# A change to a kernel

A Trainium2 kernel in Tile. Each change is traced through the code before it is run; then its result is given, and at the end why.

## The inputs

From the reference program:

~~~python
D_MODEL = 1024
BATCH = 1
SEQ = 128
DEPTH = 1
DEC_BATCH = 1
DEC_SEQ = 2048
PAST_LEN = 128
GRID_W = 64
MIX_WIDTH = D_MODEL
A_WIDTH = MIX_WIDTH // 2
B_WIDTH = MIX_WIDTH - A_WIDTH
HEAD_DIM = 64
A_HEADS = A_WIDTH // HEAD_DIM
DECAY_LORA = 64
ICLR_LORA = 64
IN_WIDTH = 4 * A_WIDTH + 4 * B_WIDTH
IN_SPLITS = tuple(int(s) for s in np.cumsum([A_WIDTH] * 4 + [B_WIDTH] * 3))
NORM_EPS = 1e-6
GN_EPS = 64e-5
kernel_name = "bidir_rwkv7_shortconv_hybrid_dit_step"
_drawn_inputs = setup_inputs
def setup_inputs(seed: int = 0) -> dict:
    key = jax.random.key(seed)
    ks = jax.random.split(key, 32)
    f32 = jnp.float32
    L = DEPTH
    def nrm(k, shape, s):
        return jax.random.normal(k, shape, f32) * s
    return {
        "x_prompt": nrm(ks[0], (BATCH, SEQ, D_MODEL), 1.0),
        "x_sample": nrm(ks[1], (DEC_BATCH, DEC_SEQ, D_MODEL), 1.0),
        "c": nrm(ks[2], (DEC_BATCH, D_MODEL), 1.0),
        "state_wkv": nrm(ks[3], (DEC_BATCH, DEPTH, 2, A_HEADS, HEAD_DIM, HEAD_DIM), 0.5),
        "c_ctx": nrm(ks[4], (D_MODEL,), 1.0),
        "w_ada": nrm(ks[5], (L, D_MODEL, 3 * D_MODEL), 0.5 * D_MODEL ** -0.5),
        "b_ada": nrm(ks[6], (L, 3 * D_MODEL), 0.02),
        "norm_g": 1.0 + nrm(ks[7], (L, D_MODEL), 0.02),
        "w_in": nrm(ks[8], (L, D_MODEL, IN_WIDTH), D_MODEL ** -0.5),
        "shift_mu": jax.random.uniform(ks[9], (L, 3, A_WIDTH), f32),
        "decay_w0": jax.random.uniform(ks[10], (L, 2, A_WIDTH), f32, -4.0, 1.0),
        "decay_down": nrm(ks[11], (L, 2, D_MODEL, DECAY_LORA), D_MODEL ** -0.5),
        "decay_up": nrm(ks[12], (L, 2, DECAY_LORA, A_WIDTH), 0.5 * DECAY_LORA ** -0.5),
        "iclr_bias": nrm(ks[13], (L, 2, A_WIDTH), 0.5),
        "iclr_down": nrm(ks[14], (L, 2, D_MODEL, ICLR_LORA), D_MODEL ** -0.5),
        "iclr_up": nrm(ks[15], (L, 2, ICLR_LORA, A_WIDTH), 0.5 * ICLR_LORA ** -0.5),
        "kk_scale": 0.85 + nrm(ks[16], (L, A_WIDTH), 0.05),
        "ka_scale": 1.0 + nrm(ks[17], (L, A_WIDTH), 0.05),
        "bonus_rk": nrm(ks[18], (L, A_WIDTH), 0.1),
        "gn_w": 1.0 + nrm(ks[19], (L, A_WIDTH), 0.02),
        "gn_b": nrm(ks[20], (L, A_WIDTH), 0.02),
        "conv_w": nrm(ks[21], (L, 3, B_WIDTH), 3.0 ** -0.5),
        "w_out": nrm(ks[22], (L, MIX_WIDTH, D_MODEL), MIX_WIDTH ** -0.5),
        "final_g": 1.0 + nrm(ks[23], (D_MODEL,), 0.02),
    }
def setup_inputs(seed=0):
    import zlib
    import numpy as np
    out = dict(_drawn_inputs(seed))
    spreads = {}
    factors = {'state_wkv': 8.0, 'gn_w': 8.0, 'gn_b': 8.0, 'final_g': 2.904}
    for name, (base, spread) in spreads.items():
        noise = np.random.default_rng([zlib.crc32(name.encode()), seed]).standard_normal(out[name].shape)
        drawn = base * np.exp(spread * noise) if base else spread * noise
        out[name] = __import__('jax').numpy.asarray(drawn.astype(out[name].dtype))
    for name, factor in factors.items():
        out[name] = (out[name] * factor).astype(out[name].dtype)
    return out
~~~

## The kernel

This version passes the check below. Parts that the changes do not touch are left out, as marked.

~~~python
import numpy as np
from contextlib import ExitStack
import concourse.bass as bass
from concourse import mybir
from concourse.masks import make_identity
F32 = mybir.dt.float32
F32R = mybir.dt.float32r
BF16 = mybir.dt.bfloat16
AF = mybir.ActivationFunctionType
ALU = mybir.AluOpType
PSUM = bass.MemoryType.PSUM
DRAM = bass.MemoryType.DRAM
NT = 2176
NCTX = 128
BLK = [(0, 384), (384, 384), (768, 384), (1152, 384), (1536, 384), (1920, 256)]
THIRD = [(0, 1), (2, 3), (4, 5)]
DEC = 0.6065306597126334
V_MU, V_W0, V_IB, V_KK, V_KA, V_RK, V_GW, V_GB, V_CW, V_NG, V_BSH, V_BSC, V_C, V_CC = (
    0, 12, 20, 28, 32, 36, 40, 44, 48, 60, 68, 76, 84, 92)
NV = 100
D_MU1, D_MUH, D_W0H, D_IBH, D_KA2, D_RKQ, D_GWH, D_GBH, D_CWH = 0, 12, 24, 32, 40, 44, 48, 52, 56
ND = 68
OPS = dict(al0=0, rh0=1, ka0=2, be0=3, be1=0, ka1=1, rh1=2, al1=3)
class Ctx:
    pass
class Pool:
    def __init__(self, K, name, side, bufs=1, space=None):
        kw = dict(space=space) if space else {}
        self.cm = K.tc.tile_pool(name=name, bufs=bufs, side=side, reuse_waits="tile", **kw)
        self.tile = self.cm.__enter__().tile
    def close(self):
        self.cm.__exit__(None, None, None)
def phase1(K):
    nc, tc, A, S = K.nc, K.tc, K.A, K.S
    V, G, P, T = nc.vector, nc.gpsimd, nc.scalar, nc.tensor
# ... lines 36 to 44 left out
    idt = cp.tile([128, 128], F32, name="idt")
    make_identity(nc, idt)
    vec = cp.tile([128, NV], F32, name="vec")
    nc.sync.dma_start(vec[:], A["vec"])
    ones = tp.tile([128, 128], F32, tag="pv", name="ones", bufs=1)
    nc.sync.dma_start(ones[:], A["cst"][:, 0:128])
    onr = cp.tile([128, 128], F32R, name="onr")
    V.tensor_copy(onr[:], ones[:])
    onf = cp.tile([128, 128], F32R, name="onf")
    V.tensor_scalar(onf[:], ones[:], 0.0, 1.0, ALU.mult, ALU.add)
    smask = ca.tile([128, 384], BF16, name="smask")
    eps = cp.tile([128, 1], F32, name="eps")
    V.memset(eps[:], 1e-6)
    nln2 = cp.tile([128, 1], F32, name="nln2")
    V.memset(nln2[:], -0.6931471805599453)
    dv = cp.tile([128, ND], F32, name="dv")
    def ts(o, i, s1, s2=None, o0=ALU.mult, o1=ALU.add, eng=V):
        if s2 is None:
            eng.tensor_scalar(o, i, s1, None, o0)
        else:
            eng.tensor_scalar(o, i, s1, s2, o0, o1)
# ... lines 66 to 73 left out
    def vcol(i):
        return vec[:, i:i + 1]
    def dcol(i):
        return dv[:, i:i + 1]
    def load_up():
        raw = ta_.tile([128, 2, 2, 512], F32, tag="x", name="upraw", bufs=1)
        for h in range(2):
            nc.sync.dma_start(raw[h * 64:h * 64 + 64], A["wup"].rearrange("n (d p) c -> p n d c", d=2))
        parts = ca.tile([128, 8, 512], F32R, tag="upx", name="ups")
        hi, lo = [parts[:, i:i + 4].rearrange("p (n d) c -> p n d c", d=2) for i in (0, 4)]
        for n in range(2):
            V.tensor_copy(hi[:, n], raw[:, n])
            V.tensor_tensor(lo[:, n], raw[:, n], hi[:, n].bitcast(F32), ALU.subtract)
            for d in range(2):
                up[n, d] = (hi[:, n, d], lo[:, n, d])
    kept = set()
    def load_w(cb):
        w = wp.tile([128, 2, 8, 128], F32R, tag="w", name=f"w{cb}_{K.u()}", bufs=4)
        if cb in kept:
            nc.sync.dma_start(w[:].bitcast(F32), S["wsp"][cb])
            return w
        raw = wp.tile([128, 8, 128], F32, tag="wr", name=f"wr{cb}_{K.u()}", bufs=2)
        nc.sync.dma_start(raw[:], A["win"][cb])
        P.copy(w[:, 0], raw[:])
        V.tensor_tensor(w[:, 1], raw[:], w[:, 0].bitcast(F32), ALU.subtract)
        nc.sync.dma_start(S["wsp"][cb], w[:].bitcast(F32))
        kept.add(cb)
        return w
    def run(gen):
        for _ in gen:
            pass
    def make_h(j, x):
        t0, n = BLK[j]
        xt, rt = x
        hh = (hr if j in (0, 3) else hl).tile([128, 2, 8, 384], F32R, tag="h", name=f"h{j}")
# ... lines 109 to 120 left out
    def dense(w, hh, n, nm):
        ps = pmm.tile([128, 384], F32, tag="mm", name=f"mm{nm}_{K.u()}")
        products(ps, w, hh, n, range(8))
        return ps
    def products(ps, w, hh, n, ks):
        for k in ks:
            T.matmul(ps[:, :n], w[:, 0, k], hh[:, 0, k, :n], start=k == 0, stop=False)
            T.matmul(ps[:, :n], w[:, 0, k], hh[:, 1, k, :n], start=False, stop=False)
            T.matmul(ps[:, :n], w[:, 1, k], hh[:, 0, k, :n], start=False, stop=k == 7)
    sc = cp.tile([128, 8, 2], F32, name="silu_c")
    th = tp.tile([128, 8, 2], F32, tag="silth", name="silth")
# ... lines 132 to 136 left out
    def load_x(j, pool=ta_, tag="x"):
        t0, n = BLK[j]
        xt = pool.tile([128, 8, 384], F32, tag=tag, name=f"x{j}")
        nc.sync.dma_start(xt[:, :, :n], A["xt"].rearrange("(k p) t -> p k t", p=128)[:, :, t0:t0 + n])
        return xt
    scp = cp.tile([128, 8, 32], F32, name="scp")
    G.memset(scp[:], 0.0)
    V.tensor_copy(scp[:, :, 0:2], sc[:])
    sel = cp.tile([128, 2], F32, name="sel")
    nc.sync.dma_start(sel[:], A["cst"][:, 512:514])
    def mod_rows(ps, wt, ks):
        for i, k in enumerate(ks):
            q = 32 * (k % 4)
            T.matmul(ps[q:q + 32, :], scp[:, k, :], wt[:, i, :], start=k < 4, stop=k >= 4)
    def parts_of(t_, n, nm, eng):
        hi = ta_.tile([128, 384], F32R, tag="hsh", name=f"hsh{nm}", bufs=1)
        lo = ta_.tile([128, 384], F32R, tag="vt", name=f"hsl{nm}", bufs=1)
        P.copy(hi[:, :n], t_[:, :n])
        eng.tensor_tensor(lo[:, :n], t_[:, :n], hi[:, :n].bitcast(F32), ALU.subtract)
        return hi, lo
    def part_sum(o, t_, n, nm, eng=G):
        hi, lo = parts_of(t_, n, nm, eng)
        ps = pax.tile([128, 384], F32, tag="ax", name=f"ps{nm}")
        T.matmul(ps[:, :n], o[:], hi[:, :n], start=True, stop=False)
        T.matmul(ps[:, :n], o[:], lo[:, :n], start=False, stop=True)
        return ps
    def norm(*a):
        run(norm_steps(*a))
        return xb[a[0]]
    def norm_steps(j, xt, eng=G):
        t0, n = BLK[j]
        acc = ta_.tile([128, 384], F32, tag="kk" if j == 1 else "nrm", name=f"ssq{j}", bufs=1)
        P.activation(acc[:, :n], xt[:, 0, :n], AF.Square)
        for k in range(1, 8):
            sq = ta_.tile([128, 384], F32, tag="t", name=f"sqx{j}_{k}", bufs=2)
# ... lines 172 to 175 left out
        ps = part_sum(onf, acc, n, f"q{j}", eng)
# ... lines 177 to 181 left out
    hsl = [hr.tile([128, 8, 512], F32, tag="h", name="wadas0")]
    hsl += [hl.tile([128, 12, 512], F32, tag="h", name=f"wadas{i}") for i in range(1, 3)]
# ... lines 184 to 187 left out
    def first_products(ws, ks):
        n = BLK[0][1]
        if ks[0] == 0:
            psf.extend(pmm.tile([128, 384], F32, tag="mm", name=f"mmf{i}_{K.u()}") for i in range(len(ws)))
        for ps, w in zip(psf[-len(ws):], ws):
            products(ps, w, hs[0], n, ks)
    psm = {}
    for i, b in enumerate((0, 2, 1, 3)):
        pr = pmm.tile([128, 512], F32, tag="mm", name=f"psrow{b}")
# ... lines 197 to 207 left out
        rows = tp.tile([128, 512], F32, tag="pv", name=f"modrow{b}", bufs=1)
        V.tensor_copy(rows[:], pr[:])
        hf = b % 2
        if hf not in psm:
            psm[hf] = pax.tile([128, 8, 2], F32, tag="ax", name=f"psmod{hf}")
        for cb in range(4):
            T.matmul(psm[hf][:, b // 2 * 4 + cb, :], rows[:, cb * 128:(cb + 1) * 128], sel[:], start=True, stop=True)
        if b >= 2:
            gs = cp.tile([128, 4, 2], F32, name=f"gs{hf}")
            sh = cp.tile([128, 4, 2], F32, name=f"sh{hf}")
# ... lines 218 to 233 left out
    NRAW = 2
    rawl = [cp.tile([128, 6, 66], F32, name=f"rawl{i}") for i in range(NRAW)]
    rawc = [cp.tile([128, 130], F32, name=f"rawc{i}") for i in range(1)]
    for t_ in rawl:
        G.memset(t_[:, :, 0:1], 0.0)
        G.memset(t_[:, :, 65:66], 0.0)
    for t_ in rawc:
        G.memset(t_[:, 0:1], 0.0)
        G.memset(t_[:, 129:130], 0.0)
    NPP = 1
    pp = [[ca.tile([128, 6, 65], F32, name=f"pp{d}_{i}") for i in range(NPP)] for d in range(2)]
    for d in range(2):
        for t_ in pp[d]:
            G.memset(t_[:, :, 64 * d:64 * d + 1], 1.0)
    carry = cp.tile([128, 2, 3, 64], F32, name="vcarry")
    cnt = dict(raw=0, rawc=0, pp=0)
    def rot(lst, key):
        i = cnt[key]
        cnt[key] = i + 1
        return lst[i % len(lst)]
    def lat_off(j):
        return 128 if j == 0 else 0
    def shifted(ps, j, mi, g, nm, bufs=2):
        t0, n = BLK[j]
        lo = lat_off(j)
        R = (n - lo) // 64
        rp = rot(rawl, "raw")
        P.copy(rp[:, :R, 1:65], ps[:, lo:n].rearrange("p (r c) -> p r c", c=64))
        q1 = tp.tile([128, 384], F32, tag="q1", name=f"q1{nm}_{K.u()}", bufs=2)
        P.activation(q1[:, :n], ps[:, :n], AF.Identity, scale=dcol(D_MU1 + mi * 4 + g))
        s = tp.tile([128, 384], F32, tag="sh", name=f"sh{nm}_{K.u()}", bufs=2)
# ... lines 265 to 269 left out
        o = ta_.tile([128, 384], F32, tag="or" if nm == "v" else f"o{nm}", name=f"o{nm}_{K.u()}", bufs=bufs)
        V.scalar_tensor_tensor(o[:, :n], s[:, :n], dcol(D_MUH + mi * 4 + g), q1[:, :n], ALU.mult, ALU.add)
        return o
    def spill(name, g, j, t_, nm):
        t0, n = BLK[j]
        dst = S[f"ops{name[2]}"][OPS[name]] if name in OPS else S[name]
        nc.sync.dma_start(dst[g * 128:(g + 1) * 128, t0:t0 + n], t_[:, :n])
    def mixA(g, j, ws, hh, lw, pre):
        t0, n = BLK[j]
        nch = n // 64
        tl = lambda tag, b=1: (tp if tag == "sg" else ta_).tile([128, 384], F32, tag=tag, name=f"{tag}_{g}_{j}_{K.u()}", bufs=b)
# ... lines 281 to 295 left out
        for d in range(2):
            cs = slice(g * 128, g * 128 + 128)
            def lup(which):
                ps = pmm.tile([128, 384], F32, tag="mm", name=f"up{which}_{K.u()}")
                hi, lo = up[which, d]
                x = lw[which * 2 + d]
                T.matmul(ps[:, :n], hi[:, cs], x[:, :n], start=True, stop=False)
                T.matmul(ps[:, :n], lo[:, cs], x[:, :n], start=False, stop=True)
                return ps
# ... lines 305 to 346 left out
    def gateA(g, j, ws, hh, bsum):
        t0, n = BLK[j]
        tl = lambda tag, b=1: (tp if tag == "sg" else ta_).tile([128, 384], F32, tag=tag, name=f"{tag}_{g}_{j}_{K.u()}", bufs=b)
        wv, wg = ws
        vS = shifted(dense(wv, hh, n, "v"), j, 2, g, "v", 1)
        psv = pax.tile([128, 3, 128], F32, tag="ax", name=f"psv{g}_{j}")
        for i in range(n // 128):
            T.transpose(psv[:, i, :], vS[:, i * 128:(i + 1) * 128], idt[:])
        vt = ta_.tile([128, 3, 128], F32, tag="vt", name=f"vt{g}_{j}", bufs=1)
# ... lines 356 to 360 left out
        mn = ta_.tile([128, 3, 2], F32, tag="vmean", name=f"vmean{g}_{j}", bufs=1)
# ... lines 362 to 374 left out
    def convB(g, j, ws, hh):
        t0, n = BLK[j]
        lo = lat_off(j)
        R = (n - lo) // 64
# ... lines 379 to 381 left out
        ct = tp.tile([128, 384], F32, tag="q1", name=f"ct{g}_{j}", bufs=2)
# ... lines 383 to 385 left out
        def taps(o, prev, mid, nxt):
            ts(o, mid, cw[1])
            if prev is not None:
                V.scalar_tensor_tensor(o, prev, cw[0], o, ALU.mult, ALU.add)
            if nxt is not None:
                V.scalar_tensor_tensor(o, nxt, cw[2], o, ALU.mult, ALU.add)
        o = tp.tile([128, 7, 64], F32, tag="ob", name=f"ob{g}_{j}", bufs=2)
# ... lines 393 to 403 left out
        pv = tp.tile([128, 8, 64], F32, tag="pv", name=f"pv{g}_{j}", bufs=1)
# ... lines 405 to 412 left out
        r1 = 1 + R
# ... lines 414 to 421 left out
    def gateB(g, j, ws, hh, conv):
# ... lines 423 to 425 left out
        R = (n - lo) // 64
# ... lines 427 to 429 left out
        sg = tp.tile([128, 384], F32, tag="sg", name=f"sgb{g}_{j}", bufs=2)
# ... lines 431 to 433 left out
        bsv = tp.tile([128, 7, 64], F32, tag="pv", name=f"bsv{g}_{j}", bufs=1)
        dst = S["mixT"][512 + g * 128:640 + g * 128]
# ... lines 436 to 449 left out
    def gate_rows():
        for b in range(2):
            pr = pmm.tile([128, 512], F32, tag="mm", name=f"psgr{b}")
            for k2 in range(4):
                wt = wp.tile([128, 2, 512], F32, tag="wr", name=f"wgate{b}{k2}", bufs=2)
# ... lines 455 to 457 left out
            rows = tp.tile([128, 512], F32, tag="pv", name=f"gaterow{b}", bufs=1)
# ... lines 459 to 461 left out
            pg = pmm.tile([2, 512], F32, tag="mm", name=f"psgate{b}")
            T.matmul(pg[:], sel[:], rows[:], start=True, stop=True)
            gr = tp.tile([2, 512], F32, tag="pv", name=f"gate{b}", bufs=1)
# ... lines 465 to 468 left out
    def lora_down(j, wd, wi, pre):
        n = BLK[j][1]
        nm = j % 2
        lw = [ta_.tile([128, 384], F32R, tag=f"lw{i}_{nm}", name=f"lw{i}_{j}") for i in range(4)]
        for which, (w, fn) in enumerate(((wd, AF.Tanh), (wi, AF.Copy))):
            ps = pre[which] if pre else dense(w, hs[j], n, f"l{which}")
            f = tp.tile([128, 384], F32, tag="q1", name=f"lf{which}_{j}", bufs=2)
# ... lines 476 to 482 left out
    def coming(j, j2):
        yield from norm_steps(j, load_x(j))
        yield from make_h(j, xb[j])
        yield from norm_steps(j2, load_x(j2))
    for t3, js in enumerate(THIRD):
        wd, wi = wlora if t3 == 0 else (load_w(32), load_w(33))
        lws, pre, conv, sums = {}, {}, {}, {}
        more = coming(*THIRD[t3 + 1]) if t3 < 2 else iter(())
        WA, WB = ((4, 0), (8, 12)), ((20, 24), (28, 16))
        early = gate_rows() if t3 == 0 else iter(())
        def prepare(j):
            if j not in hs:
                if t3 == 0:
                    pre[0] = psf[2:]
                    mraw = ta_.tile([128, 384], F32, tag="t", name="smaskraw", bufs=2)
                    nc.sync.dma_start(mraw[:], A["cst"][:, 128:512])
                    V.tensor_copy(smask[:], mraw[:])
                run(make_h(j, xb[j]))
            lws[j] = lora_down(j, wd, wi, psf[:2] if j == 0 else None)
# ... lines 502 to 528 left out
        def partB(g, j, h, wb):
            if h == 0:
                conv[g, j] = convB(g, j, wb, hs[j])
            else:
                gateB(g, j, wb, hs[j], conv.pop((g, j)))
# ... lines 534 to 552 left out
        for _ in early:
# ... lines 554 to 556 left out
def layout(I):
# ... lines 558 to 577 left out
    cst[:, 128:512] = (np.arange(384) % 64 != 0).astype(np.float32)
    return dict(x=x, xt=xt, win=win, wup=wup, wada=wada, vec=vec, cst=cst)
SCR = {}
for _d in range(2):
    SCR[f"ops{_d}"] = (4, 512, NT)
    SCR[f"pc{_d}"] = (512, 34)
SCR.update(vt=(NT, 512), sg=(512, NT), q=(512, NT), mixT=(1024, NT))
NST = 17
MORD = ("Ff", "GgD", "", "Q")
ON_DVE = ""
LA = 3
ORDER_END = ('LbbbL', 'UU', 'U', '', 'BBB', '', '', '', '')
ORDER = ('LbbbL', '', 'U', 'U', 'U', '', 'BBB', '', '')
def phase2(K):
    nc, tc, A, S = K.nc, K.tc, K.A, K.S
    V, G, P, T = nc.vector, nc.gpsimd, nc.scalar, nc.tensor
    D = nc.sync.dma_start
    MF, MG, ME = (0, 1), (0, 1), (2, 3)
    B = Ctx()
    O = Ctx()
    O.scaled = None
    def setup_first():
        O.r0 = Pool(K, "p2r0", "right")
        O.rI = Pool(K, "p2rI", "right")
        O.r1 = Pool(K, "p2r1", "right")
        O.pm = Pool(K, "p2m", "right", 2, PSUM)
        B.msk = O.r0.tile([128, 4, 128], F32, name="msk")
        B.mkg = O.r0.tile([128, 2, 128], F32, name="mkg")
        for i, j in enumerate((0, 2, 4, 5)):
            D(B.msk[:, i], A["msk"][:, j, 0:128])
        for i, j in enumerate((1, 3)):
            D(B.mkg[:, i], A["msk"][:, j, 64:192])
        B.I2 = O.r0.tile([128, 64], F32, name="I2")
        D(B.I2[:], A["i2"])
        B.idt = O.r0.tile([128, 128], F32, name="idt2")
        D(B.idt[:], A["idt"])
        B.hm = O.r0.tile([128, 2], F32, name="hm")
        D(B.hm[:], A["cst"][:, 514:516])
        B.slots = []
        for i in range(2):
            new_slot(O.r0)
        B.bd = ring(O.r1, 2, [128, 8, 128], "bd", zero)
        B.rr = ring(O.r1, 2, [128, 5, 8, 64], "rr", presetR)
    def new_slot(pool):
        i = len(B.slots)
        B.slots.append([tuple(pool.tile([128, 8, w], F32, tag=f"{n}{i}{d}", name=f"{n}{i}{d}", bufs=1) for n, w in (("F", 128), ("GA", 128), ("Q", 64))) for d in range(2)])
    def spare(i, name, dt):
        tags = ["F10", "GA10", "F11", "GA11", "F00", "F01", "GA00", "GA01"]
        if i >= 8:
            return O.rI.tile([128, 1024], dt, tag="ab", name=name, bufs=2)
        return O.r0.tile([128, 1024], dt, tag=tags[i], name=name, bufs=1)
    def setup_rest():
        O.l0 = Pool(K, "p2l0", "left")
        O.l1 = Pool(K, "p2l1", "left")
        O.p2 = Pool(K, "p2s", "left", 2, PSUM)
        O.pS = Pool(K, "p2S", "left", 4, PSUM)
        O.r2 = Pool(K, "p2r2", "right")
        new_slot(O.r2)
        cp = O.l0
        vec = cp.tile([128, 4], F32, name="vec2")
        D(vec[:], A["vec"][:, V_GW:V_GW + 4])
        B.gwh = cp.tile([128, 4], F32, name="gwh")
        V.tensor_scalar(B.gwh[:], vec[:], 0.5, None, ALU.mult)
        B.geps = cp.tile([128, 1], F32, name="geps")
        V.memset(B.geps[:], 64e-5)
        B.pc = cp.tile([64, 2, 8, 34], F32, name="pc")
        for d in range(2):
            D(B.pc[:, d], S[f"pc{d}"].rearrange("(e c) n -> c e n", c=64))
        lt = ring(O.l1, 2, [128, 2, 8, 128], "stl", lambda t_: presetS(vl(t_)))
        rt = ring(O.l1, 2, [128, 2, 2, 8, 64], "str", presetS)
        B.lt, B.rt = lambda: vl(lt()), rt
        B.bu = O.l1.tile([128, 16, 32], F32, name="bu")
        B.zb = O.l1.tile([128, 2, 8, 128], F32, name="zb")
        zero(B.zb)
    def ring(pool, n, shape, name, init=None):
        l = [pool.tile(shape, F32, name=f"{name}{i}") for i in range(n)]
        if init:
            for t_ in l:
                init(t_)
        st = [0]
        def get():
            st[0] += 1
            return l[(st[0] - 1) % n]
        return get
    def copy(k, dst, src, negate=False):
        if negate:
            if k in ON_DVE:
                V.tensor_scalar(dst, src, -1.0, None, ALU.mult)
            else:
                P.activation(dst, src, AF.Copy, scale=-1.0)
        else:
            (V.tensor_copy if k in ON_DVE else P.copy)(dst, src)
    def zero(t_):
        G.memset(t_[:], 0.0)
    i2b = lambda n: B.I2[:].unsqueeze(1).broadcast_to((128, n, 64))
    def presetR(t_):
        V.tensor_copy(t_[:, 2], i2b(8))
    def vl(t_):
        return t_[:].rearrange("p h u (b t) -> p b h u t", b=2)
    def presetS(t_):
        for hd in range(2):
            V.tensor_copy(t_[0:64, 0, hd], B.I2[0:64].unsqueeze(1).broadcast_to((64, 8, 64)))
    def tl(shape, tag, b, pool=None, dt=F32):
        return (pool or O.l0).tile(shape, dt, tag=tag, name=f"{tag}_{K.u()}", bufs=b)
    stages = []
    for p in range(4):
        for b in range(4):
            stages.append([(0, [(p, 2 + 8 * b + u) for u in range(8)], b), (1, [(p, 2 + 8 * (3 - b) + u) for u in range(8)], 3 - b)])
    stages.insert(15, [(d, [(u // 2, u % 2) for u in range(8)], None) for d in range(2)])
    def load(dst, d, k, units, part):
        a, b = part.start, part.stop
        p, c0 = units[0]
        n = len(units)
        src = S[f"ops{d}"][k]
        if p == units[-1][0]:
            D(dst[part], src[p * 128 + a:p * 128 + b, c0 * 64:(c0 + n) * 64].rearrange("p (u t) -> p u t", t=64))
        else:
            src = src[p * 128:(p + n // 2) * 128, 0:128].rearrange("(g p) t -> p g t", p=128)[part]
            for u in range(2):
                D(dst[part].rearrange("p (g u) t -> p u g t", u=2)[:, u], src[:, :, u * 64:u * 64 + 64])
    def load_v(dst, units):
        if units[0][0] == units[-1][0]:
            p, c0 = units[0]
            D(dst.rearrange("t u h v -> t u (h v)"), S["vt"][c0 * 64:(c0 + 8) * 64, p * 128:(p + 1) * 128].rearrange("(u t) c -> t u c", t=64))
        else:
            for u in range(2):
                D(dst.rearrange("t (g u) h v -> t u g (h v)", u=2)[:, u], S["vt"][u * 64:u * 64 + 64, :].rearrange("t (g c) -> t g c", g=4))
    H0, H1, FULL = slice(0, 64), slice(64, 128), slice(0, 128)
    def make_bd(t_, src):
        copy("b", t_[0:64, :, 64:128], src[0:64])
        copy("c", t_[64:128, :, 0:64], src[64:128])
    def load_stk(t_, g, k, us):
        units = g.units[us]
        p, c0 = units[0]
        src = S[f"ops{g.d}"][k]
        n = 4 if p == units[-1][0] else 2
        for i in range(4 // n):
            dst = t_[0:64, 1, :, us.start + n * i:us.start + n * (i + 1)]
            x = src[(p + i) * 128:(p + i + 1) * 128, c0 * 64:(c0 + n) * 64]
            if t_ is g.rt:
                D(dst.rearrange("c h u t -> c h (u t)"), x.rearrange("(h c) t -> c h t", h=2))
            else:
                for hd in range(2):
                    D(dst[:, hd], x[hd * 64:hd * 64 + 64].rearrange("c (u t) -> c u t", t=64))
    def half(g, n):
        h = n if g.d == 0 else 1 - n
        return slice(h * 4, h * 4 + 4)
    def partL(s):
        st = Ctx()
        st.g = []
        for gi, (d, units, blk) in enumerate(stages[s]):
            g = Ctx()
            st.g.append(g)
            g.d, g.units, g.blk = d, units, blk
            g.rr = B.rr()
            if blk is None:
                for i, k in ((0, 0), (1, 1), (3, 2), (4, 3)):
                    load(g.rr[:, i], d, k, units, FULL)
            else:
                p, c0 = units[0]
                src = S[f"ops{d}"][:, p * 128:(p + 1) * 128, c0 * 64:(c0 + 8) * 64]
                for i, k in ((0, 0), (3, 2)):
                    D(g.rr[:, i:i + 2].rearrange("p k u t -> p k (u t)"), src[k:k + 2].rearrange("k p t -> p k t"))
        return st
    def partM(s, st):
        at = S["at"][s]
        for gi, g in enumerate(st.g):
            d = g.d
            rr = g.rr
            pb, qb = B.bd(), B.bd()
            make_bd(pb, rr[:, 0])
            make_bd(qb, rr[:, 4])
            g.F, g.GA, q = B.slots[s % LA][gi]
            g.Q = q[:].rearrange("p (k u) t -> p k (u t)", u=2)
            def transposes():
                pq = O.pm.tile([128, 4, 128], F32, tag="m", name=f"psQ{s}_{gi}")
                for k in range(4):
                    T.transpose(pq[:, k, :], rr[:, 4, 2 * k:2 * k + 2, :].rearrange("p u t -> p (u t)"), B.idt[:])
                copy("q", g.Q, pq[:])
            def product(h, dst, w, x, mask, nm):
                ps = O.pm.tile([128, 4, 128], F32, tag="m", name=f"ps{nm}{s}_{gi}_{h}")
                for i in range(4):
                    u = h * 4 + i
                    T.matmul(ps[:, i, :].rearrange("p (a b) -> p a b", b=64), w[:, u, :], x[:, :, u, :], start=True, stop=True)
                V.tensor_tensor(dst[:, h * 4:h * 4 + 4, :], ps[:], mask.unsqueeze(1).broadcast_to((128, 4, 128)), ALU.mult)
            def blocks():
                dg = tl([128, 8, 32], "dg", 1, O.rI)
                P.activation(dg[:], g.GA[:, :, 64:96], AF.Identity, scale=B.hm[:, 0:1])
                V.scalar_tensor_tensor(dg[:], g.GA[:, :, 96:128], B.hm[:, 1:2], dg[:], ALU.mult, ALU.add)
                nc.scalar.dma_start(at[gi * 8:gi * 8 + 8].rearrange("u s b j i -> (s b j) u i"), dg[:])
            F = lambda h: product(h, g.F, pb, rr[:, 2:4], B.msk[:, MF[d]], "F")
            GA = lambda h: product(h, g.GA, qb, rr[:, 1::-1], B.mkg[:, MG[d]], "G")
            ops = dict(Q=transposes, F=lambda: F(0), f=lambda: F(1), G=lambda: GA(0), g=lambda: GA(1), D=blocks)
            for piece in MORD:
                for c in piece:
                    ops[c]()
                yield
    def partI(s, st):
        at = S["at"][s]
        ab = tl([128, 32, 32], "ab", 2, O.rI)
        for h in range(2):
            D(ab[h * 64:h * 64 + 64].rearrange("p j i -> p (j i)"), at.rearrange("u s b j i -> (u s b) (j i)"))
        zt = tl([128, 16, 32], "zt", 2, O.rI)
        zf = zt[:].rearrange("p a b -> p (a b)")
        tmp = tl([128, 512], "ztmp", 1, O.rI)
        dg = tl([128, 16], "dgp", 1, O.rI)
        G.memset(zt[:], 0.0)
        for h in range(2):
            G.memset(zf[h * 64:(h + 1) * 64, h:512:34], 1.0)
        G.tensor_copy(dg[:], ab[:].rearrange("p j i -> p (j i)")[:, 1:1024:66])
        G.tensor_scalar(zf[0:64, 1:512:34], dg[0:64], -1.0, None, ALU.mult)
        tv = tmp[:].rearrange("p (j m) -> p j m", m=16)
        G.tensor_tensor(tv, ab[:, :, 0:32:2], dg[:].unsqueeze(1).broadcast_to((128, 32, 16)), ALU.mult)
        G.tensor_tensor(ab[:, :, 1:32:2], ab[:, :, 1:32:2], tv, ALU.subtract)
        for m in range(15):
            j, kn, n = 2 * m, m + 1, 30 - 2 * m
            tv = tmp[:, :kn * 2 * n].rearrange("p (q r i) -> p q r i", r=2, i=n)
            G.tensor_tensor(tv, ab[:, j:j + 2, j + 2:32].unsqueeze(1).broadcast_to((128, kn, 2, n)),
                            zt[:, :kn, j:j + 2].unsqueeze(3).broadcast_to((128, kn, 2, n)), ALU.mult)
            for r in range(2):
                G.tensor_tensor(zt[:, :kn, j + 2:32], zt[:, :kn, j + 2:32], tv[:, :, r], ALU.subtract)
        G.dma_start(S["zt"][s].rearrange("h u s b q i -> (h u s b) (q i)"), zf)
    def first_states(g):
        for u, (p, c) in enumerate(g.units):
            if g.blk is None and c == g.d:
                G.memset(g.sv[0:64, u], 0.0)
            elif g.blk is not None and c == (2 if g.d == 0 else 33):
                D(g.sv[0:64, u], S["sti"][:, g.d, 2 * p:2 * p + 2, :])
    def center_states():
        x = O.rI.tile([64, 16, 64], F32, tag="ab", name="st0", bufs=2)
        D(x[:], A["st0"].rearrange("k d h v -> k (d h) v"))
        mn = O.rI.tile([64, 16], F32, tag="dgp", name="st0mean", bufs=1)
        V.tensor_reduce(mn[:], x[:], mybir.AxisListType.X, ALU.add)
        V.tensor_scalar(mn[:], mn[:], -1.0 / 64, None, ALU.mult)
        V.tensor_tensor(x[:], x[:], mn[:].unsqueeze(2).broadcast_to((64, 16, 64)), ALU.add)
        D(S["sti"].rearrange("k d h v -> k (d h) v"), x[:])
    def partW(s, st):
        for g in st.g:
            g.lt, g.rt = B.lt(), B.rt()
            g.fs, g.gs = (g.lt, g.rt) if g.d == 0 else (g.rt, g.lt)
            g.E = []
        for n in range(2):
            for g in st.g:
                us = half(g, n)
                load_stk(g.fs, g, 2, us)
                load_stk(g.gs, g, 1, us)
                for i in range(2):
                    r = slice(64 - i * 64, 128 - i * 64)
                    copy("g", g.gs[64:128, 1, i, us], g.GA[r, us, 0:64])
                    k = us.start // 2
                    copy("h", g.gs[64:128, 0, :, us.start + i:us.stop:2], g.Q[i * 64:i * 64 + 64, k:k + 2].rearrange("p k (h c) -> p h k c", h=2))
                if n == 0:
                    g.sv = tl([128, 8, 2, 64], "sv", 4)
                    load_v(g.sv[64:128], g.units)
                    first_states(g)
            if n == 0:
                st.zc = tl([128, 16, 32], "zc", 1, O.l1)
                for h in range(2):
                    D(st.zc[h:128:2], S["zt"][s][h].rearrange("u s b q i -> (s b q) u i"))
            yield
    def partU(s, st):
        st.zr = tl([128, 16, 32], "zr", 1, O.l1)
        r = V.transpose(st.zr[:].rearrange("p u i -> p (u i)"), st.zc[:].rearrange("p u i -> p (u i)"))
        if O.scaled is not None:
            tc.add_manual_dep(r.ins, O.scaled.name, mybir.DependencyInfo(mybir.DependencyClass.NoSync, mybir.DependencyReason.DATA), reason="order")
        yield
        pu = O.p2.tile([128, 16, 32], F32, tag="s", name=f"psU{s}")
        rows = [(slice(sl * 64, sl * 64 + 32), slice(sl * 64 + 32, sl * 64 + 64)) for sl in range(2)]
        for u in range(16):
            for r0, r1 in rows:
                T.matmul(pu[r1, u, :], st.g[u // 8].GA[r0, u % 8, 96:128], st.zr[r0, u, :], start=True, stop=True)
        for r0, r1 in rows:
            copy("u", B.bu[r1], pu[r1])
        yield
        pw = O.p2.tile([128, 16, 32], F32, tag="s", name=f"psW{s}")
        for u in range(16):
            for r0, r1 in rows:
                T.matmul(pw[r0, u, :], B.bu[r1, u, :], st.zc[r1, u, :], start=True, stop=True)
        zf = B.zb[:].rearrange("p d u c -> p (d u) c")
        for r0, r1 in rows:
            for r in (r0, r1):
                copy("z", zf[r, :, r], st.zc[r])
            copy("n", zf[r0, :, r1], pw[r0], True)
# ... lines 861 to 864 left out
    def partB(s, st):
        for n in range(2):
            for gi, g in enumerate(st.g):
                us = half(g, n)
                g.E.append(tl([128, 4, 2, 128], "E", 4))
                px = O.p2.tile([128, 4, 128], F32, tag="s", name=f"psX{s}_{gi}_{n}")
                for i in range(4):
                    T.matmul(px[:, i, :], B.zb[:, gi, us.start + i, :], g.F[:, us.start + i, :], start=True, stop=True)
                for hd in range(2):
                    copy("x" if hd else "y", g.fs[64:128, :, hd, us], px[64 - hd * 64:128 - hd * 64].rearrange("p u (b t) -> p b u t", b=2), True)
            yield
            for h2 in range(2):
                for gi, g in enumerate(st.g):
                    us = half(g, n)
                    k = (h2 if g.d == 0 else 1 - h2) * 2
                    pe = O.p2.tile([128, 2, 2, 128], F32, tag="s", name=f"psE{s}_{gi}_{n}{h2}")
                    for i in range(2):
                        for hd in range(2):
                            T.matmul(pe[:, i, hd, :].rearrange("p (b t) -> p b t", b=2), g.lt[:, :, hd, us.start + k + i].rearrange("p b t -> p (b t)"), g.rt[:, :, hd, us.start + k + i], start=True, stop=True)
                    V.tensor_tensor(g.E[n][:, k:k + 2].rearrange("p a b c -> p (a b) c"), pe[:].rearrange("p a b c -> p (a b) c"),
                                    B.msk[:, ME[g.d]].unsqueeze(1).broadcast_to((128, 4, 128)), ALU.mult)
                yield
    def partS(s, st, nxt):
        sp = {}
        for i in range(8):
            for gi, g in enumerate(st.g):
# ... lines 891 to 901 left out
                if i % 4 == 0:
                    sp[gi] = O.pS.tile([128, 4, 2, 64], F32, tag="S", name=f"psS{s}_{gi}_{i}")
# ... lines 904 to 930 left out
        src = ps[64:128].rearrange("p q h v -> p q (h v)")
# ... lines 932 to 939 left out
    def finish(p, blk, y):
# ... lines 941 to 944 left out
        else:
            parts = [(p, slice(0, 512))]
        def fetch(nm, t_):
            if blk is None:
                D(t_[:].rearrange("p (g t) -> p g t", t=128), S[nm][:, 0:128].rearrange("(g p) t -> p g t", p=128))
            else:
                D(t_[:], S[nm][p * 128:(p + 1) * 128, t0:t0 + 512])
# ... lines 952 to 970 left out
        pt = O.p2.tile([128, 512], F32, tag="s", name=f"psT{K.u()}")
# ... lines 972 to 990 left out
    def first(s):
        sts[s] = partL(s)
        yield from partM(s, sts[s])
        partI(s, sts[s])
    def early():
        setup_first()
        center_states()
        for s in range(2):
            yield from first(s)
    def main():
        setup_rest()
        run = lambda gen: [None for _ in gen]
        W = partW(0, sts[0])
# ... lines 1004 to 1009 left out
        for _ in range(3):
            next(bb)
        tail = iter(())
        for s in range(NST):
            st = sts.pop(s)
            more = s + 1 < NST
            W = partW(s + 1, sts[s + 1]) if more else iter(())
# ... lines 1017 to 1019 left out
            def emit(k):
                for c in (ORDER if s < NST - 2 else ORDER_END)[k]:
                    next(gens[c], None)
# ... lines 1023 to 1069 left out
    one = np.ones((64, 64), np.float32)
    m = np.ones((128, 6, 192), np.float32)
    row, col = r[:, None], r[None, :]
# ... lines 1073 to 1079 left out
    return dict(st0=st0, msk=m, i2=i2, idt=np.eye(128, dtype=np.float32))
SCR2 = dict(at=(NST, 16, 2, 2, 32, 32), zt=(NST, 2, 16, 2, 2, 16, 32), nst=(64, 2, 8, 64), sti=(64, 2, 8, 64))
def phase3(K):
    nc, tc, A, S = K.nc, K.tc, K.A, K.S
    V, G, P, T = nc.vector, nc.gpsimd, nc.scalar, nc.tensor
    D = nc.sync.dma_start
    O = Ctx()
    wk = {}
    CONV, ATT = (4, 5, 6, 7), (0, 1, 2, 3)
    TILES = [5, 6, 7, 8, 9, 10, 11, 12, 0, 13, 14, 15, 16, 1, 2, 3, 4]
    AHEAD = TILES[:3]
    z0 = {}
    def load_k(k, hi, lo, eng):
        raw = O.r.tile([128, 1024], F32, tag="raw", name=f"woraw{k}", bufs=2)
        D(raw[:], A["wout"][k * 128:(k + 1) * 128, :])
        P.copy(hi[:], raw[:])
        eng.tensor_tensor(lo[:], raw[:], hi[:].bitcast(F32), ALU.subtract)
        wk[k] = (hi, lo)
    def load_m(pool, i, ks, b):
        t0 = i * 128
        a = "c" if ks is CONV else "a"
        mx = O.r.tile([128, 4, 128], F32, tag="raw", name=f"mx{a}{i}", bufs=2)
        D(mx[:], S["mixT"].rearrange("(k p) t -> p k t", p=128)[:, ks[0]:ks[0] + 4, t0:t0 + 128])
        mh = pool.tile([128, 4, 128], F32R, tag=f"mh{a}", name=f"mh{a}{i}", bufs=b)
        ml = pool.tile([128, 4, 128], F32R, tag=f"ml{a}", name=f"ml{a}{i}", bufs=b)
        P.copy(mh[:], mx[:])
        V.tensor_tensor(ml[:], mx[:], mh[:].bitcast(F32), ALU.subtract)
        return mh, ml
    def products(ps, ms, cs, ks, start, stop):
        mh, ml = ms
        for n, k in enumerate(ks):
            hi, lo = wk[k]
            T.matmul(ps[:], mh[:, n], hi[:, cs], start=start and n == 0, stop=False)
            T.matmul(ps[:], mh[:, n], lo[:, cs], start=False, stop=False)
            T.matmul(ps[:], ml[:, n], hi[:, cs], start=False, stop=stop and n == 3)
    HALF = [slice(0, 512), slice(512, 1024)]
    def weights():
        O.r = Pool(K, "p3r", "right")
        O.pr = Pool(K, "p3pr", "right", 2, PSUM)
        O.pu = O.pr
        for k in CONV:
            load_k(k, *[O.r.tile([128, 1024], F32R, name=f"wo{a}{k}") for a in "hl"], V)
        z0[AHEAD[0]] = O.r.tile([128, 1024], F32, name="z0_0")
    def ahead():
        for i in AHEAD:
            ms = load_m(O.r, i, CONV, 1)
            if i not in z0:
                z0[i] = K.spare(5 + len(z0), f"z0_{i}", F32)
            for h in range(2):
                ps = O.pr.tile([128, 512], F32, tag="u", name=f"psa{i}_{h}")
                products(ps, ms, HALF[h], CONV, True, True)
                P.copy(z0[i][:, HALF[h]], ps[:])
                yield
    def tail():
        O.l = Pool(K, "p3l", "left")
        for k in ATT:
            load_k(k, *[K.spare((8, 9, 4, 5, 0, 1, 2, 3)[k * 2 + n], f"wo{a}{k}", F32R) for n, a in enumerate("hl")], G)
        gb = O.l.tile([128, 2, 1024], F32, name="gb")
        for s in range(2):
            D(gb[:, s], S["gate"][s:s + 1, :].broadcast_to((128, 1024)))
        fg = O.l.tile([128, 1024], F32, name="fg")
        D(fg[:], A["fg"].broadcast_to((128, 1024)))
        eps = O.l.tile([128, 1], F32, name="eps3")
        V.memset(eps[:], 1e-6)
        yield
        def tl(shape, tag, i, dt=F32, b=2):
            return O.l.tile(shape, dt, tag=tag, name=f"{tag}{i}", bufs=b)
        for i in TILES:
# ... lines 1148 to 1158 left out
            for n, cs in enumerate(HALF):
                ps = O.pu.tile([128, 512], F32, tag="u", name=f"psu{i}_{cs.start}")
# ... lines 1161 to 1177 left out
    def rest(gen):
        O.pl = Pool(K, "p3pl", "left", 6, PSUM)
        O.pu = O.pl
        for _ in gen:
            pass
        for p in (O.pl, O.pr, O.l, O.r):
            p.close()
    K.weights, K.ahead, K.tail, K.rest = weights, ahead, tail, rest
def layout3(I):
    f = lambda n: np.asarray(I[n], np.float32)
    return dict(wout=np.ascontiguousarray(f("w_out")[0]), bgate=np.ascontiguousarray(f("b_ada")[:, 2048:]),
                fg=np.ascontiguousarray(f("final_g")[None]))
def build(nc, tc, A, outs):
    K = Ctx()
    K.nc, K.tc, K.A = nc, tc, A
    n = [0]
    def u():
        n[0] += 1
        return n[0]
# ... lines 1197 to 1206 left out
def kernel(**inputs):
# ... lines 1208 to 1210 left out
    L = {**layout(inputs), **layout2(inputs), **layout3(inputs)}
    nc = _bacc.Bacc("TRN2", target_bir_lowering=False, num_devices=1)
    arrays = {f"in_{k}": v for k, v in L.items()}
    A = {k: nc.dram_tensor(f"in_{k}", v.shape, F32, kind="ExternalInput").ap() for k, v in L.items()}
    outs = {"y": nc.dram_tensor("out_y", (NT, 1024), F32, kind="ExternalOutput").ap(),
            "nst": nc.dram_tensor("out_nst", (64, 2, 8, 64), F32, kind="ExternalOutput").ap()}
# ... lines 1217 to 1222 left out
~~~

## The check

Each version is built for the chip and then run in the instruction-level simulator with its race detector on. The run must end, and the outputs must be finite and agree with the reference within bounds. A version can fail by a data race, a semaphore race, a deadlock, NaN or inf, wrong values, a read of memory that it has not written, or a refusal by the build. The simulator fills memory that was never written with NaN and refuses most reads of bytes that still belong to an earlier tile. Tile gives a tile its slot at its first write; tiles of one tag take their slots in the order in which the code first writes them, while other ready work may be reordered; a deadlock over slots is found when the kernel is built.

## Change 1, to the kernel above

~~~diff
--- before.py
+++ after.py
@@ -586,6 +586,7 @@
 MORD = ("Ff", "GgD", "", "Q")
 ON_DVE = ""
 LA = 3
+NRR = 2
 ORDER_END = ('LbbbL', 'UU', 'U', '', 'BBB', '', '', '', '')
 ORDER = ('LbbbL', '', 'U', 'U', 'U', '', 'BBB', '', '')
 def phase2(K):
@@ -616,8 +617,7 @@
         B.slots = []
         for i in range(2):
             new_slot(O.r0)
-        B.bd = ring(O.r1, 2, [128, 8, 128], "bd", zero)
-        B.rr = ring(O.r1, 2, [128, 5, 8, 64], "rr", presetR)
+        B.rr = ring(O.r1, NRR, [128, 5, 8, 64], "rr", presetR)
     def new_slot(pool):
         i = len(B.slots)
         B.slots.append([tuple(pool.tile([128, 8, w], F32, tag=f"{n}{i}{d}", name=f"{n}{i}{d}", bufs=1) for n, w in (("F", 128), ("GA", 128), ("Q", 64))) for d in range(2)])
@@ -647,7 +647,7 @@
         rt = ring(O.l1, 2, [128, 2, 2, 8, 64], "str", presetS)
         B.lt, B.rt = lambda: vl(lt()), rt
         B.bu = O.l1.tile([128, 16, 32], F32, name="bu")
-        B.zb = O.l1.tile([128, 2, 8, 128], F32, name="zb")
+        B.zb = O.l1.tile([128, 2, 8, 64], F32, name="zb")
         zero(B.zb)
     def ring(pool, n, shape, name, init=None):
         l = [pool.tile(shape, F32, name=f"{name}{i}") for i in range(n)]
@@ -703,9 +703,10 @@
             for u in range(2):
                 D(dst.rearrange("t (g u) h v -> t u g (h v)", u=2)[:, u], S["vt"][u * 64:u * 64 + 64, :].rearrange("t (g c) -> t g c", g=4))
     H0, H1, FULL = slice(0, 64), slice(64, 128), slice(0, 128)
-    def make_bd(t_, src):
-        copy("b", t_[0:64, :, 64:128], src[0:64])
-        copy("c", t_[64:128, :, 0:64], src[64:128])
+    def rows64(i):
+        return slice(i * 64, i * 64 + 64)
+    def place(u, hd):
+        return hd if u < 4 else 1 - hd
     def load_stk(t_, g, k, us):
         units = g.units[us]
         p, c0 = units[0]
@@ -744,9 +745,6 @@
         for gi, g in enumerate(st.g):
             d = g.d
             rr = g.rr
-            pb, qb = B.bd(), B.bd()
-            make_bd(pb, rr[:, 0])
-            make_bd(qb, rr[:, 4])
             g.F, g.GA, q = B.slots[s % LA][gi]
             g.Q = q[:].rearrange("p (k u) t -> p k (u t)", u=2)
             def transposes():
@@ -756,17 +754,19 @@
                 copy("q", g.Q, pq[:])
             def product(h, dst, w, x, mask, nm):
                 ps = O.pm.tile([128, 4, 128], F32, tag="m", name=f"ps{nm}{s}_{gi}_{h}")
-                for i in range(4):
-                    u = h * 4 + i
-                    T.matmul(ps[:, i, :].rearrange("p (a b) -> p a b", b=64), w[:, u, :], x[:, :, u, :], start=True, stop=True)
-                V.tensor_tensor(dst[:, h * 4:h * 4 + 4, :], ps[:], mask.unsqueeze(1).broadcast_to((128, 4, 128)), ALU.mult)
+                for i in range(2):
+                    for m in range(2):
+                        for hd in range(2):
+                            u, r = m * 4 + h * 2 + i, rows64(hd)
+                            T.matmul(ps[rows64(place(u, hd)), m * 2 + i, :].rearrange("p (a b) -> p a b", b=64), w[r, u, :], x[r, :, u, :], start=True, stop=True)
+                V.tensor_tensor(dst[:].rearrange("p (m u) c -> p m u c", m=2)[:, :, h * 2:h * 2 + 2], ps[:].rearrange("p (m u) c -> p m u c", m=2), mask.unsqueeze(1).unsqueeze(1).broadcast_to((128, 2, 2, 128)), ALU.mult)
             def blocks():
                 dg = tl([128, 8, 32], "dg", 1, O.rI)
                 P.activation(dg[:], g.GA[:, :, 64:96], AF.Identity, scale=B.hm[:, 0:1])
                 V.scalar_tensor_tensor(dg[:], g.GA[:, :, 96:128], B.hm[:, 1:2], dg[:], ALU.mult, ALU.add)
                 nc.scalar.dma_start(at[gi * 8:gi * 8 + 8].rearrange("u s b j i -> (s b j) u i"), dg[:])
-            F = lambda h: product(h, g.F, pb, rr[:, 2:4], B.msk[:, MF[d]], "F")
-            GA = lambda h: product(h, g.GA, qb, rr[:, 1::-1], B.mkg[:, MG[d]], "G")
+            F = lambda h: product(h, g.F, rr[:, 0], rr[:, 2:4], B.msk[:, MF[d]], "F")
+            GA = lambda h: product(h, g.GA, rr[:, 4], rr[:, 1::-1], B.mkg[:, MG[d]], "G")
             ops = dict(Q=transposes, F=lambda: F(0), f=lambda: F(1), G=lambda: GA(0), g=lambda: GA(1), D=blocks)
             for piece in MORD:
                 for c in piece:
@@ -822,8 +822,7 @@
                 load_stk(g.fs, g, 2, us)
                 load_stk(g.gs, g, 1, us)
                 for i in range(2):
-                    r = slice(64 - i * 64, 128 - i * 64)
-                    copy("g", g.gs[64:128, 1, i, us], g.GA[r, us, 0:64])
+                    copy("g", g.gs[64:128, 1, i, us], g.GA[rows64(place(us.start, i)), us, 0:64])
                     k = us.start // 2
                     copy("h", g.gs[64:128, 0, :, us.start + i:us.stop:2], g.Q[i * 64:i * 64 + 64, k:k + 2].rearrange("p k (h c) -> p h k c", h=2))
                 if n == 0:
@@ -855,23 +854,29 @@
                 T.matmul(pw[r0, u, :], B.bu[r1, u, :], st.zc[r1, u, :], start=True, stop=True)
         zf = B.zb[:].rearrange("p d u c -> p (d u) c")
         for r0, r1 in rows:
-            for r in (r0, r1):
-                copy("z", zf[r, :, r], st.zc[r])
-            copy("n", zf[r0, :, r1], pw[r0], True)
+            for r, c in ((r0, slice(0, 32)), (r1, slice(32, 64))):
+                copy("z", zf[r, :, c], st.zc[r])
+            copy("n", zf[r0, :, 32:64], pw[r0], True)
         yield
     ynew = {}
     held = {}
     pend = []
     def partB(s, st):
         for n in range(2):
+            px = []
+            for gi, g in enumerate(st.g):
+                g.E.append(tl([128, 4, 2, 128], "E", 4))
+                px.append(O.p2.tile([128, 4, 128], F32, tag="s", name=f"psX{s}_{gi}_{n}"))
+            for i in range(4):
+                for gi, g in enumerate(st.g):
+                    u = half(g, n).start + i
+                    for r in range(2):
+                        T.matmul(px[gi][rows64(r if gi == 0 else 1 - r), i, :], B.zb[rows64(r), gi, u, :], g.F[rows64(r), u, :], start=True, stop=True)
             for gi, g in enumerate(st.g):
                 us = half(g, n)
-                g.E.append(tl([128, 4, 2, 128], "E", 4))
-                px = O.p2.tile([128, 4, 128], F32, tag="s", name=f"psX{s}_{gi}_{n}")
-                for i in range(4):
-                    T.matmul(px[:, i, :], B.zb[:, gi, us.start + i, :], g.F[:, us.start + i, :], start=True, stop=True)
                 for hd in range(2):
-                    copy("x" if hd else "y", g.fs[64:128, :, hd, us], px[64 - hd * 64:128 - hd * 64].rearrange("p u (b t) -> p b u t", b=2), True)
+                    r = place(us.start, hd)
+                    copy("x" if hd else "y", g.fs[64:128, :, hd, us], px[gi][rows64(r if gi == 0 else 1 - r)].rearrange("p u (b t) -> p b u t", b=2), True)
             yield
             for h2 in range(2):
                 for gi, g in enumerate(st.g):
~~~

### Trace

**Step 1. Hunks in order.**
- H1: constant `NRR = 2`.
- H2: the ring `B.bd` (two zeroed [128,8,128] tiles in `O.r1`) is removed. `B.rr` keeps 2 tiles.
- H3: `B.zb` shrinks from [128,2,8,128] to [128,2,8,64].
- H4: `make_bd` is removed. `rows64` and `place` are added.
- H5: the `B.bd()` and `make_bd` calls leave `partM`, and with them four ScalarE copies per group.
- H6: `product` issues 8 matmuls with K=64, M=64, N=128 into one tile `ps` (pool `O.pm`, tag "m"). The mask multiply uses a 4-D view. The weights are now `rr[:, 0]` and `rr[:, 4]`.
- H7: the copy "g" in `partW` reads `g.GA` rows through `place`.
- H8: the copies "z" and "n" in `partU` write 64 columns.
- H9: `partB` allocates both `px` tiles first (pool `O.p2`, tag "s"), issues K=64 matmuls interleaved over `gi`, and copies out of remapped rows.

**Step 2. H1, H2, H5.** The ring count stays 2 and SBUF use falls. The removed copies carried the order load of `rr` → `bd` → matmul. The matmuls now read their weights from `rr` themselves, so for the weights too the dependency on `D(g.rr[:, i:i + 2]...)` attaches to them. `partL` writes indices 0, 1, 3 and 4, and `presetR` writes 2, all before `partM`.

**Step 3. Shapes in `product`.** `w[r, u, :]` is [64,64] and `x[r, :, u, :]` is [64,2,64]. Both start at partition 0 or 64. The output is [64,2,64] at partition 0 or 64. The Trainium skill, "TensorE: Matmul & The Clock Gate", states that the tile row comes from the operands' start partition and the tile column from the output's, at 0/32/64/96. These positions are legal. `ps` is 4·128·4 = 2048 B, one bank.

**Step 4. The loop by hand, h=0.** Each entry gives operand rows → output partitions and slot.
1. i=0, m=0, hd=0: u=0, rows 0:64 → 0:64, slot 0.
2. hd=1: u=0, rows 64:128 → 64:128, slot 0.
3. m=1, hd=0: u=4, `place`=1, rows 0:64 → 64:128, slot 2.
4. hd=1: u=4, `place`=0, rows 64:128 → 0:64, slot 2.
5. i=1, m=0, hd=0: u=1, rows 0:64 → 0:64, slot 1.
6. u=1, rows 64:128 → 64:128, slot 1.
7. u=5, rows 0:64 → 64:128, slot 3.
8. u=5, rows 64:128 → 0:64, slot 3.

For h=1 the units are 2, 6, 3, 7 in the same pattern. All four slots are written on all 128 partitions. Each matmul has `start=True, stop=True`, so the cleared written-bits harm no open group.

**Step 5. Do two row tiles write the same bank × quadrant with nothing between them?** Matmul 2 (row tile 64) and matmul 3 (row tile 0) are adjacent, and both write partitions 64:128 of the `ps` bank, in slots 0 and 2. Matmuls 4 and 5 do the same on partitions 0:64, in slots 2 and 1. The Trainium skill, "PSUM — Partial Sum Buffer", states that different row tiles cannot access one bank at the same time, that software must synchronise them, and that two such writes into one bank × quadrant raised the collision error. It also states that a different address in the same bank × quadrant still collides. Matmuls start and finish in program order, but matmuls on different tiles overlap in time. Tile gives two TensorE instructions queue order only, so no data dependency adds a wait. No printed line separates them.

**Step 6. Is this pattern already present in the passing code?** In `partU`, `pu[r1, u, :]` takes rows 0:32 → partitions 32:64 and rows 64:96 → partitions 96:128. `pw` takes rows 32:64 → 0:32 and rows 96:128 → 64:96. In both tiles each quadrant is written by one row tile only. `mod_rows` uses full K with column tiles. The old `product` used K=128, a single row tile. Two row tiles meeting in one quadrant is therefore new, and `place` causes it by swapping at u ≥ 4 while `m` puts units below and above 4 in one tile. The finding is an unordered PSUM bank conflict at the first `F(0)` of stage 0.

**Step 7. The mask multiply.** Slot `m*2+i` maps to `dst` unit `m*4 + h*2 + i`, which equals `u`. There is one PSUM input and three free dims. Each `g.F` and `g.GA` unit is covered by h=0 and h=1 together, and `MORD` runs "Ff" and "Gg" before "D".

**Step 8. The row convention.** In the old code `pb[0:64,:,64:128]` sent head 0 to rows 64:128, so head `hd` sat at `1-hd` for every unit. Now head `hd` sits at `place(u, hd)`. The mask was applied over both halves with the heads swapped, and it fits the new order only if the two halves are equal. `layout2` is partly left out, so this is not shown. `blocks`, `partI` and `partU` work per row slot `s` and carry the placement through unchanged.

**Step 9. H7.** `us.start` is 0 or 4. For 0, head i is read from `rows64(i)`. For 4 it is read from `rows64(1-i)`. Both agree with Step 4, since `half` never mixes units below and above 4.

**Step 10. H3, H8.** For `sl`=0, rows 0:32 get columns 0:32 from `zc` and 32:64 from −`pw`, and rows 32:64 get columns 32:64. For `sl`=1 the same holds at rows 64:128. The block at `r1`, columns 0:32, stays at the value from `zero(B.zb)`. These are the old diagonal blocks, packed, and every byte read has been written.

**Step 11. H9, slots and values.** Two `px` tiles are live on tag "s", whose pool has 2 buffers. `psX_0` and `psX_1` are first written in code order, and both are released by copies that read what these matmuls write. Interleaving with `pu`, `pw` and `pt` depends on `main`, which is partly left out. Two E tiles per n, with 4 buffers, are allocated as before. For gi=0, row r goes to partitions r. For gi=1 it goes to 1−r. The copy reads `rows64(r if gi == 0 else 1 - r)` with `r = place(us.start, hd)`, which is the matching half.

**Step 12. H9, banks.** In `px[0]` partitions 0:64 are always written by row tile 0 and 64:128 by row tile 64. In `px[1]` the assignment is reversed but just as fixed. Each quadrant has one row tile, so the quadrant-level conflict of Step 5 does not arise here. The two tiles are in separate banks.

**Step 13. Weighing.** Indices, coverage and values agree on the printed lines, and space shrinks. The one fault found is in `product`: matmuls 2/3, 4/5 and 6/7 come from different row tiles and write one bank × quadrant back to back with queue order only. It occurs on every call, first in stage 0, ahead of any possible value trouble in `partB`. A check in the builder could refuse it earlier, but nothing printed shows one. The forecast is a data race of the PSUM bank-conflict kind.

Verdict before the run: it fails with a data race (chance of passing: 30 in 100).

### Result

The version failed with a data race.

~~~text
PsumBankConflict: PSUM bank conflict (core 0): PE WRITE(psF0_0_0_9293) and the earlier PE WRITE(psF0_0_0_9293) both use PSUM bank 6, partitions 64-95, and nothing orders them: the earlier instruction is PE instruction #5052 and engine PE is only synchronized with PE instructions through #4994. PSUM collision: two Tensor Engine matmuls from different row tiles (stationary operands at SBUF partitions 64 and 0, tiling mode 64x64) write the same PSUM bank quadrant (partitions 64-127 and 64-127) without ordering. The PE array runs different row tiles of one tiling mode concurrently; on trn2 this is NRT error 1004 (PSUM_COLLISION) at 4 or more fp32 columns per matmul and silently wrong sums at 1-2 columns.
Prior Instruction I-9295 :  PE Matmult out=[dt.float32@psF0_0_0_9293_set+32768:[[512, 64], [1, 128]]] in=[dt.float32@rr0_9278_set+164864:[[2560, 64], [512, 2], [1, 64]], dt.float32@rr0_9278_set+163840:[[2560, 64], [1, 64]]] start_tensor_calc=True stop_tensor_calc=True tile_size=(64, 64) tile_position=(64, 64) 
Current Instruction I-9296 :  PE Matmult out=[dt.float32@psF0_0_0_9293_set+33024:[[512, 64], [1, 128]]] in=[dt.float32@rr0_9278_set+1280:[[2560, 64], [512, 2], [1, 64]], dt.float32@rr0_9278_set+256:[[2560, 64], [1, 64]]] start_tensor_calc=True stop_tensor_calc=True tile_size=(64, 64) tile_position=(0, 64) 
~~~

## Trying a fix

Step 5 found this: I-9295 (`tile_position=(64, 64)`) and I-9296 (`(0, 64)`) are its matmuls 2 and 3, writing psF0_0_0_9293 slots 0 and 2. Giving each `m` its own `ps` fixes one row tile per quadrant and keeps the four placements that `place` introduced.

~~~diff
--- before.py
+++ after.py
@@ -754,11 +754,13 @@
                 copy("q", g.Q, pq[:])
             def product(h, dst, w, x, mask, nm):
-                ps = O.pm.tile([128, 4, 128], F32, tag="m", name=f"ps{nm}{s}_{gi}_{h}")
+                ps = [O.pm.tile([128, 2, 128], F32, tag="m", name=f"ps{nm}{s}_{gi}_{h}{m}") for m in range(2)]
                 for i in range(2):
                     for m in range(2):
                         for hd in range(2):
                             u, r = m * 4 + h * 2 + i, rows64(hd)
-                            T.matmul(ps[rows64(place(u, hd)), m * 2 + i, :].rearrange("p (a b) -> p a b", b=64), w[r, u, :], x[r, :, u, :], start=True, stop=True)
-                V.tensor_tensor(dst[:].rearrange("p (m u) c -> p m u c", m=2)[:, :, h * 2:h * 2 + 2], ps[:].rearrange("p (m u) c -> p m u c", m=2), mask.unsqueeze(1).unsqueeze(1).broadcast_to((128, 2, 2, 128)), ALU.mult)
+                            T.matmul(ps[m][rows64(place(u, hd)), i, :].rearrange("p (a b) -> p a b", b=64), w[r, u, :], x[r, :, u, :], start=True, stop=True)
+                for m in range(2):
+                    u = m * 4 + h * 2
+                    V.tensor_tensor(dst[:, u:u + 2, :], ps[m][:], mask.unsqueeze(1).broadcast_to((128, 2, 128)), ALU.mult)
             def blocks():
                 dg = tl([128, 8, 32], "dg", 1, O.rI)
~~~

In `ps[0]` row tile 0 writes only partitions 0:64 and row tile 64 only 64:128; `ps[1]` has the reverse. Live tiles have separate banks, and reuse waits for the mask multiply. Both `O.pm` buffers are now held by one product, but each is released by its own multiply, so no circular wait appears and the PSUM total stays. The remaining risks are equal mask halves, which rest on left-out lines, and the first run of the new `partB`. Chance of passing: 83 in 100.

The patched version passed the check.

With one `ps` per `m` the check reports no unordered bank conflict, though the patched version was not run on a chip. Each `ps` still takes writes of two row tiles, on different quadrants of its bank. The patch cures the fault and keeps `place` and the K=64 split. One call now holds both `O.pm` buffers, so the next product's matmuls must wait for a mask multiply, and each call has two multiplies. The forecast left equal mask halves to left-out lines; the values agreed.

## Why change 1 failed

The rule is that different row tiles of one tiling mode run concurrently, so their writes to one bank quadrant need ordering. It stands in the message and, as measured, in the Trainium skill, "PSUM — Partial Sum Buffer". These matmuls write 128 columns, so a chip would be harmed too. Before the change, K=128 made each matmul one row tile. That page also quotes a vendor rule worded per bank, which leaves two row tiles on different quadrants of one bank open on a chip.

The trace in hindsight. Step 5 decided it, on the table of Step 4.

Step 8 (equal mask halves, `layout2` left out) and Step 11 (slots of tag "s", `main` left out) rested on unseen lines. The patched version keeps `place`, the same masks and `partB`, and its pass settles both in the simulator. The failure came at run time, so the builder refusal left open in Step 13 did not occur. Step 12 tested `px` per quadrant only, although Step 5 had cited the per-bank wording, and the pass does not settle that for the chip.

To carry over. When matmuls of one tiling mode in different row tiles write one PSUM bank, as after splitting K=128 into K=64, list for each bank quadrant the operand start partitions of the matmuls that write it. More than one, with only queue order between them, is a collision even on disjoint columns.
